# Two-layer transformer trunk with a recurrent mixer and latent attention

A Trainium2 kernel in Tile, and a series of changes to it. Each change is traced through the code, then its result is given.

The kernel carries 256 tokens of width 2048 through a first layer with a recurrent mixer and MLP and a second layer with latent attention and MLP, both modulated by columns held in `mods`. Weights are loaded by DMA into `raw`, split by `hilo` into a high and a low F32R part, and multiplied in three PE products that accumulate in PSUM banks. In the first stage a loop over four column blocks `cb` forms shifted inputs, runs the low-rank products and builds `V` by adding one partial product per block. The recurrent stage is made of generators: up to `LONG` copies of `rwkv_tile` step together while `project_rk` or `out_start` is advanced between the steps. Tile derives all semaphores and slot waits from the traced accesses, so the order in which the generators are advanced fixes the order of first writes within each tag.

## The inputs

The reference program's inputs, by name, type and shape:

~~~text
x: float32 [1, 256, 2048]
c: float32 [1, 2048]
positions: int32 [1, 256]
ada_w: float32 [2, 2048, 12288]
ada_b: float32 [2, 12288]
norm_g: float32 [2, 4, 2048]
mlp_up: float32 [2, 2048, 8192]
mlp_down: float32 [2, 8192, 2048]
rw_mu: float32 [1, 6, 2048]
rw_rkv: float32 [1, 3, 2048, 2048]
rw_w0: float32 [1, 2048]
rw_w1: float32 [1, 2048, 96]
rw_w2: float32 [1, 96, 2048]
rw_a0: float32 [1, 2048]
rw_a1: float32 [1, 2048, 96]
rw_a2: float32 [1, 96, 2048]
rw_g1: float32 [1, 2048, 256]
rw_g2: float32 [1, 256, 2048]
rw_kk: float32 [1, 2048]
rw_ka: float32 [1, 2048]
rw_rk: float32 [1, 32, 64]
rw_lnx: float32 [1, 2, 2048]
rw_o: float32 [1, 2048, 2048]
mla_dq: float32 [1, 2048, 512]
mla_qnorm: float32 [1, 512]
mla_uq: float32 [1, 512, 16, 192]
mla_o: float32 [1, 2048, 2048]
kv_in_g: float32 [2048]
kv_down: float32 [2048, 576]
kv_norm: float32 [512]
kv_uk: float32 [512, 16, 128]
kv_uv: float32 [512, 16, 128]
~~~

## The kernel

This version passes the check below. Parts that the changes do not touch are left out, as marked.

~~~python
import math
from itertools import chain
from contextlib import ExitStack, nullcontext
import numpy as np
import concourse.bass as bass
import concourse.tile as tile
from concourse import mybir
from concourse._compat import with_exitstack
from concourse.masks import make_identity
F32 = mybir.dt.float32
F32R = mybir.dt.float32r
I32 = mybir.dt.int32
AF = mybir.ActivationFunctionType
ALU = mybir.AluOpType
AX = mybir.AxisListType
PSUM = bass.MemoryType.PSUM
P = 128
D = 2048
KT = D // P
T = 256
F = 4 * D
DL = 96
GL = 256
QH = 16
NB = 4
C_LORA = 512
ROPE = 64
EPS = 1e-6
GN_EPS = 64e-5
STAGGER = 9
XV = 2
RATE_R = 0.85
RATE_T = 0.75
PACE = 2.5
RATE_M = 0.68
RATE_L = 0.25
RATE_H = 1.0
RATE_O = 1.0
KO = 12
LONG = 3
WB = 2
WB_MLP = 4
WB_MLA = 4
MORE_MLP = 3
MORE_MLA = 0
EARLY = 3
KAPPA = 0.5 * math.exp(-0.5)
SCALE = (128 + 64) ** -0.5
NEG = -3.0e38
ADA_LATER = [(0, 2), (0, 3), (0, 4), (0, 5)] + [(1, m) for m in range(6)]
COLS = {}
def _cols():
    at = 0
    for name, n in (
        ("norm_g", 128), ("ada_b", 192), ("mu", 96), ("kk", 16), ("ka", 16), ("rk", 16),
        ("ln0", 16), ("ln1", 16), ("kv_in_g", 16), ("kv_norm", 4), ("qnorm", 4), ("c", 16),
    ):
        COLS[name] = at
        at += n
    return at
NCOLS = _cols()
@with_exitstack
def trunk_kernel(ctx: ExitStack, tc: tile.TileContext, a, out, dbg=None):
    nc = tc.nc
    PE, DVE, ACT, POOL, SP = nc.tensor, nc.vector, nc.scalar, nc.gpsimd, nc.sync
    def pool(stack, name, bufs, **kw):
        return stack.enter_context(tc.tile_pool(name=name, bufs=bufs, reuse_waits="tile", **kw))
# ... lines 68 to 72 left out
    def splits(stack, n):
        split["hi"] = split["lo"] = pool(stack, "split", n)
        split["more"] = None
    def psum(stack, **n):
        banks.clear()
        for k, b in n.items():
            banks[k] = pool(stack, f"ps_{k}", b, space=PSUM)
    def pbank(name="pjt"):
        return banks["pj"].tile([P, 512], F32, tag="pj", name=name)
    def rbank(name="rwt"):
        return banks["rw"].tile([P, 512], F32, tag="rw", name=name)
    ident = cp.tile([P, P], F32, name="ident")
    make_identity(nc, ident)
    ones = cp.tile([P, 1], F32, name="ones")
    POOL.memset(ones, 1.0)
    pcol = cp.tile([P, NCOLS], F32, name="pcol")
    SP.dma_start(pcol, a["pcols"])
    def col(name, i):
        c0 = COLS[name] + i
        return pcol[:, c0 : c0 + 1]
    def cols(name, i, n):
        c0 = COLS[name] + i
        return pcol[:, c0 : c0 + n]
    kc = cp.tile([P, 3 * P + 2 + 2 + 8 + 64], F32, name="kc")
# ... lines 97 to 106 left out
    def rsqrt(x, n, tag, scale=1.0):
        y = sp.tile([P, n], F32, tag=tag + "y", name="rsy")
        DVE.tensor_scalar(y.bitcast(I32), x.bitcast(I32), -0.5, float(SEED), ALU.mult, ALU.add)
        t = sp.tile([P, n], F32, tag=tag + "t", name="rst")
        u = sp.tile([P, n], F32, tag=tag + "u", name="rsu")
        def xyy():
            if n == 1:
                DVE.scalar_tensor_tensor(t, y, x, y, ALU.mult, ALU.mult)
            else:
                DVE.tensor_mul(t, y, y)
                DVE.tensor_mul(t, t, x)
        xyy()
        DVE.scalar_tensor_tensor(y, t, -C1, y, ALU.add, ALU.mult)
        xyy()
        a_, g_ = C0 * C0, -C0 * scale
        DVE.tensor_scalar(u, t, 0.375 * a_ * a_ * g_, -1.25 * a_ * g_, ALU.mult, ALU.add)
        DVE.tensor_mul(u, u, t)
        DVE.scalar_tensor_tensor(y, u, 1.875 * g_, y, ALU.add, ALU.mult)
        return y
    def hilo(hi, lo, x):
        ACT.copy(hi, x)
        return DVE.tensor_sub(lo, x, hi.bitcast(F32))
    room_for = [None]
    def load(src, n=2048, ahead=False):
        raw = room_for[0]() if room_for[0] else None
        if raw is not None:
            SP.dma_start(raw[:, :n], src)
            return raw
        more = split.get("more")
        if more and not ahead:
            split["turn"] += 1
        raw = (more if more and not ahead and split["turn"] > EARLY else wp).tile([P, 2048], F32, tag="raw", name="raw")
        SP.dma_start(raw[:, :n], src)
        return raw
    ada_it = [iter(())]
    rate = [0.0]
    due = [0.0]
    def pump(n):
        due[0] += n
        while due[0] >= 1:
            due[0] -= 1
            if next(ada_it[0], 0) == 0:
                return
    def unit(src, n=2048, part=1024, room=None):
        raw = load(src, n)
        parts = []
        for c0 in range(0, n, part):
# ... lines 154 to 156 left out
            else:
                hi = split["hi"].tile([P, 1024], F32R, tag="whi", name="whi")
                lo = split["lo"].tile([P, 1024], F32R, tag="wlo", name="wlo")
            hilo(hi[:, :m], lo[:, :m], raw[:, c0 : c0 + m])
            parts.append((hi, lo))
            pump(rate[0])
        return parts
    def mm3(ps, lh, ll, rh, rl, start, stop):
        PE.matmul(ps, lh, rh, start=start, stop=False)
        PE.matmul(ps, lh, rl, start=False, stop=False)
        PE.matmul(ps, ll, rh, start=False, stop=stop)
    def mm3w(ps, wh, wl, xh, xl, start, stop):
        PE.matmul(ps, wh, xh, start=start, stop=False)
        PE.matmul(ps, wh, xl, start=False, stop=False)
        PE.matmul(ps, wl, xh, start=False, stop=stop)
    def up_unit(src, x2, ps):
        for half, (hi, lo) in enumerate(unit(src)):
            for j in range(8):
                kt = half * 8 + j
                s = slice(j * P, (j + 1) * P)
                PE.matmul(ps, hi[:, s], x2[:, kt].rearrange("p e t -> p (e t)"), start=(kt == 0), stop=False)
                PE.matmul(ps[:, T:], lo[:, s], x2[:, kt, 0, :], start=False, stop=(kt == KT - 1))
    def down_units(srcs, xh, xl, pss, kts, stop=True):
        n = len(kts)
        at = 0
        for src in srcs:
            for hi, lo in unit(src):
                for j in range(2):
                    kt = kts[at]
                    s = slice(j * 512, (j + 1) * 512)
                    for t in range(2):
                        q = slice(t * P, (t + 1) * P)
                        mm3(pss[t], xh[:, kt, q], xl[:, kt, q], hi[:, s], lo[:, s], at == 0, stop and at == n - 1)
                    at += 1
    def part_products(ps, t, kt, part, xh, xl, start, stop):
        q = slice(t * P, (t + 1) * P)
        hi, lo, at = part
        s = slice(at * 512, at * 512 + 512)
        mm3(ps, xh[:, kt, q], xl[:, kt, q], hi[:, s], lo[:, s], start, stop)
    def down_halves(srcs, xh, xl, pss, kts, first):
        parts = [p_ for src in srcs for p_ in unit(src)]
        with tc.manual_schedule(engines={mybir.EngineType.PE}):
            for t in range(2):
                for at, kt in enumerate(kts):
                    part_products(pss[t], t, kt, (*parts[at // 2], at % 2), xh, xl, first and at == 0, at == len(kts) - 1)
    cact = cp.tile([P, KT], F32, name="cact")
    ce = cp.tile([P, KT], F32, name="ce")
# ... lines 204 to 207 left out
    sel = cp.tile([P, 1], F32, name="sel")
    SP.dma_start(sel, a["sel"])
    mods = {}
    for l in range(2):
        for m in range(6):
            mods[l, m] = cp.tile([P, KT], F32, name=f"mod{l}{m}")
    def mod_cols(l, m, cb, acc):
        ps = banks["ad"].tile([P, 512], F32, tag="ad", name="modc")
        for j in range(4):
            PE.matmul(ps[:, j : j + 1], acc[:, j * P : (j + 1) * P], sel, start=True, stop=True)
        kt = cb * 4
        DVE.tensor_add(mods[l, m][:, kt : kt + 4], ps[:, 0:4], cols("ada_b", (l * 6 + m) * KT + kt, 4))
    last_ada = [None]
    def ada_pe(l, m, cb, c32, pool):
        ps = banks["ad"].tile([P, 512], F32, tag="ad", name="adap")
        for g in range(4):
# ... lines 224 to 229 left out
            if g == 3:
                acc = pool.tile([P, 512], F32, tag="adap", name="adap", bufs=1)
# ... lines 232 to 237 left out
    def ada_steps(crow):
        for at, (l, m) in enumerate(ADA_LATER):
            part = sp.tile([P, KT, 2], F32, tag="adpart", name="adpart")
# ... lines 241 to 254 left out
    def settle():
        rate[0] = 0.0
        if half_done[0]:
            next(ada_it[0])
    def need(*lm):
        while not done.issuperset(lm):
            next(ada_it[0])
    def gate_rows(l, m, g):
        gc = sp.tile([P, KT], F32, tag="gc", name="gc")
        DVE.tensor_mul(gc, mods[l, m], cols("norm_g", (l * 4 + g) * KT, KT))
        for n in range(4):
            ps = rbank("grow")
            for j in range(4):
                kt = n * 4 + j
                PE.matmul(ps[:, j * P : (j + 1) * P], gc[:, kt : kt + 1].broadcast_to([P, P]), ident,
                          start=True, stop=True)
            yield n, ps
    def scale_cols(l, m, g, name):
        t = cp.tile([P, KT], F32, name=name)
        return t
    crow = pool(ctx, "crow", 1).tile([P, D], F32, name="crow")
    ap_ = pool(ctx, "ap", 1)
    def big(name):
        return ap_.tile([P, 2, D], F32, tag="big", name=name)
    def sums(tag, n, width, eps=EPS):
        ss = sp.tile([P, 2, n + 1], F32, tag=tag, name=tag)
        POOL.memset(ss[:, :, n : n + 1], width * eps)
        return ss
    def rstd(ss, t, width, tag):
        v = sp.tile([P, 1], F32, tag=tag + "v", name="rrv")
        DVE.tensor_reduce(v, ss[:, t, :], AX.X, ALU.add)
        return rsqrt(v, 1, tag, math.sqrt(width))
    x_in = a["x"].rearrange("(t p) d -> p t d", p=P)
    junk_p = [None]
    def square_sum(x, dst):
        j = junk_p[0].tile([P, 1024], mybir.dt.bfloat16, tag="junk", name="junk", bufs=1)
        ACT.activation(j[:, : x.shape[-1]], x, AF.Square, accum_out=dst)
    with ExitStack() as s0:
        sps, sz = (s0.enter_context(ExitStack()) for _ in range(2))
        psum(sps, pv=4, lr=2, rw=1, ad=1)
        splits(s0, WB)
        p1 = pool(s0, "p1", 1)
        XS = []
        xs0 = p1.tile([P, 4, 4, T], F32R, tag="xs0", name="xs")
        def xs_at(w, z, kt):
            return XS[kt // 4][:, 2 * w + z, kt % 4, :]
        with ExitStack() as s1:
# ... lines 302 to 306 left out
            V = big("V")
            spots, spot_at = [], [0]
            def spot():
                b_ = max(len(XS), 1)
                at = spot_at[0] % (3 + 2 * (4 - b_))
                spot_at[0] += 1
                if at < 3:
                    return None
                if not spots:
                    b_ += (at - 3) // 2
                    t_ = p1.tile([P, 2, 2048], F32, tag=f"xs{b_}", name="early")
                    spots.extend([t_[:, 0], t_[:, 1]])
                return spots.pop(0)
            room_for[0] = spot
            c32 = p3.tile([P, KT, 32], F32, name="c32", bufs=1)
            DVE.tensor_copy(c32, cact.unsqueeze(2).broadcast_to([P, KT, 32]))
            for n in range(4):
                ps = banks["pv"].tile([P, 512], F32, tag="pv", name="crows")
                for j in range(4):
                    kt = n * 4 + j
                    PE.matmul(ps[:, j * P : (j + 1) * P], cact[:, kt : kt + 1].broadcast_to([P, P]), ident, start=True, stop=True)
                ACT.copy(crow[:, n * 512 : (n + 1) * 512], ps)
            for _ in ada_pe(0, 1, 0, c32, p3):
                pass
            x = p2.tile([P, 2, D], F32, name="x")
            for t in range(2):
# ... lines 333 to 339 left out
            A = cp.tile([P, KT], F32, name="A0")
            lr = [banks["lr"].tile([P, 512], F32, tag="lr", name=f"lr{z}") for z in range(2)]
            zero = p3.tile([P, 1], F32R, name="zero", bufs=1)
# ... lines 343 to 347 left out
            zf = p3.tile([P, 2 * T], F32, name="zf", bufs=1)
            lw_un = {}
            for _ in ada_pe(0, 0, 0, c32, p3):
                pass
            first_done = last_ada[0]
            xsv = {}
            def value_part(cb, n):
                pss = [banks["pv"].tile([P, 512], F32, tag="pv", name=f"pv{t}") for t in range(2)]
                down_units([a["wv"][n, cb]], *xsv[cb], pss, list(range(4)))
                for t in range(2):
                    v = V[:, t, n * 512 : (n + 1) * 512]
                    if cb == 0:
                        ACT.copy(v, pss[t])
                    else:
                        DVE.tensor_add(v, pss[t], v)
            for cb in range(4):
                for z, n in (("lwa", 8 * DL), ("lg1", 1024)):
                    raw = load(a[z][cb], n)
                    lw_un[z] = [p3.tile([P, n], F32R, tag=z + "hl"[e], name=z, bufs=1) for e in range(2)]
                    hilo(*lw_un[z], raw[:, :n])
                at = iter(())
                if cb < 3:
                    at = chain(ada_pe(0, 1, cb + 1, c32, p3), ada_pe(0, 0, cb + 1, c32, p3))
                ks = slice(cb * 4, cb * 4 + 4)
                xsv[cb] = [p3.tile([P, 4, T], F32R, tag=f"xsv{z}", name="xsv", bufs=XV) for z in range(2)]
                XS.append(p1.tile([P, 4, 4, T], F32R, tag=f"xs{cb}", name="xs") if cb else xs0)
                spots.clear()
                spot_at[0] = 0
                DVE.scalar_tensor_tensor(A[:, ks], mods[0, 1][:, ks], 1.0, cols("norm_g", cb * 4, 4), ALU.add, ALU.mult)
                for kt in range(cb * 4, cb * 4 + 4):
                    if cb and kt % 4:
                        value_part(cb - 1, kt % 4)
                    next(at, 0)
                    next(at, 0)
                    ps = rbank("trx")
                    with tc.issue_after(first_done) if cb == 0 else nullcontext():
                        for t in range(2):
                            PE.transpose(ps[:, t * P : (t + 1) * P], x[:, t, kt * P : (kt + 1) * P], ident)
                    h = p6.tile([P, T + 1], F32, tag="h", name="h")
                    POOL.memset(h[:, 0:1], 0.0)
                    ACT.activation(h[:, 1:], ps[:, :T], AF.Identity, scale=A[:, kt : kt + 1], bias=mods[0, 0][:, kt : kt + 1])
                    d = p6.tile([P, T], F32, tag="d", name="d")
                    DVE.tensor_sub(d, h[:, :T], h[:, 1:])
                    for j in (3, 4, 5, 2, 0, 1):
                        xs = p6.tile([P, T], F32, tag="xs", name="xs")
                        DVE.scalar_tensor_tensor(xs, d, col("mu", j * KT + kt), h[:, 1:], ALU.mult, ALU.add)
                        if j >= 3:
                            hi = p6.tile([P, T], F32R, tag="xlh", name="xlh")
                            lo = p6.tile([P, T], F32R, tag="xll", name="xll")
                        elif j == 2:
                            hi, lo = (z[:, kt - cb * 4, :] for z in xsv[cb])
                        else:
                            hi, lo = xs_at(j, 0, kt), xs_at(j, 1, kt)
                        hilo(hi, lo, xs)
                        if j == 3 or j == 4:
                            q = (kt % 4) * 2 * DL + (j - 3) * DL
                            wh, wl = lw_un["lwa"]
                            mm3w((pw if j == 3 else pa)[:DL], wh[:, q : q + DL], wl[:, q : q + DL], hi, lo, False, False)
                        elif j == 5:
                            q = (kt % 4) * 256
                            wh, wl = lw_un["lg1"]
                            for g in range(2):
                                mm3w(pg[g], wh[:, q + g * P : q + g * P + P], wl[:, q + g * P : q + g * P + P], hi, lo, False, False)
                value_part(cb, 0)
            for z in range(2):
                PE.matmul(lr[z], zero.broadcast_to([P, P]), zero.broadcast_to([P, 512]), start=False, stop=True)
# ... lines 414 to 416 left out
            zw_h = pz.tile([P, T], F32R, name="zwh")
            zw_l = pz.tile([P, T], F32R, name="zwl")
            za_h = pz.tile([P, T], F32R, name="zah")
            za_l = pz.tile([P, T], F32R, name="zal")
            sg_h = pz.tile([P, 2, T], F32R, name="sgh")
            sg_l = pz.tile([P, 2, T], F32R, name="sgl")
# ... lines 423 to 427 left out
            for g in range(2):
                gt = p3.tile([P, T], F32, tag="gt", name="gt")
                ACT.activation(gt, pg[g], AF.Tanh, scale=0.5)
                DVE.tensor_scalar(gt, gt, 0.5, 0.5, ALU.mult, ALU.add)
                hilo(sg_h[:, g, :], sg_l[:, g, :], gt)
            for n in range(1, 4):
                value_part(3, n)
        if dbg:
            dbg("V", V)
        sps.close()
        ada_it[0] = ada_steps(crow)
        with ExitStack() as s2:
# ... lines 440 to 443 left out
            kah = p4.tile([P, KT], F32, name="kah")
            kac = p4.tile([P, KT], F32, name="kac")
            DVE.tensor_scalar(kah, cols("ka", 0, KT), 0.5, None, ALU.mult)
            DVE.tensor_scalar(kac, cols("ka", 0, KT), -0.5, 1.0, ALU.mult, ALU.add)
            def tmp(tag, shape=(T,), bufs=1, dt=F32):
                return p5.tile([P, *shape], dt, tag=tag, name=tag, bufs=bufs)
            def v3(x):
                return x.rearrange("p (c t) -> p c t", c=2)
            rks = {}
            rate[0] = RATE_R
            Tts = []
            for j in range(LONG):
                Tt = p4.tile([P, 4, P], F32, name=f"Tt{j}")
                POOL.memset(Tt, 0.0)
                Tts.append(Tt)
            def project_rk(i):
                ps = banks["rk"].tile([P, 512], F32, tag="rk", name="rk")
                res = []
                for w, name in enumerate(("wr", "wk")):
                    raw = load(a[name][i])
                    o = slice(w * T, (w + 1) * T)
                    for half in range(2):
                        hi = split["hi"].tile([P, 1024], F32R, tag="whi", name="whi")
                        lo = split["lo"].tile([P, 1024], F32R, tag="wlo", name="wlo")
                        hilo(hi, lo, raw[:, half * 1024 : half * 1024 + 1024])
                        pump(rate[0])
                        for j in range(8):
                            kt = half * 8 + j
                            s = slice(j * P, (j + 1) * P)
                            mm3w(ps[:, o], hi[:, s], lo[:, s], xs_at(w, 0, kt), xs_at(w, 1, kt), kt == 0, kt == KT - 1)
                            if j % 2:
                                yield
                    res.append(tmp("rk"[w] + "S"))
                    ACT.copy(res[w], ps[:, o])
                rks[i] = res
            def rwkv_tile(i):
                K1 = DL + 1
                def tbank(name, k):
                    return banks[k].tile([P, 512], F32, tag=k, name=name)
# ... lines 483 to 500 left out
                ACT.activation(v3(pinv), cum[:, :, 1:], AF.Exp, scale=KAPPA)
                sc = tmp("sc", (2,), LONG)
                ACT.activation(sc[:, 0:1], cum[:, 1, 0:1], AF.Exp, scale=KAPPA)
                pf = cum
# ... lines 505 to 514 left out
                for c in range(2):
                    PE.matmul(st[:, 2 * c : 2 * c + 2], sq[:, c * P : (c + 1) * P], bo2, start=True, stop=True)
                rinv = tmp("rinv", (4,), LONG)
                DVE.tensor_scalar(rinv, st[:, 0:4], 1e-24, None, ALU.max)
                DVE.reciprocal(rinv, rinv)
                AR = tmp("AR", (2, 2, P), LONG)
# ... lines 521 to 530 left out
                DVE.tensor_mul(kt_, k_, t1)
                rb = tmp("rb", bufs=LONG)
                DVE.scalar_tensor_tensor(rb, r_, col("rk", i), kt_, ALU.mult, ALU.mult)
                DVE.tensor_mul(kt_, kt_, pinv)
                yield
                def matrices(lhs, M):
# ... lines 537 to 542 left out
                    for h in range(2):
                        if M is MB:
                            for c in range(2):
                                ACT.activation(M[:, h, c, :, :].rearrange("p x t -> p (x t)"), pm[h][:, c * T : (c + 1) * T],
                                               AF.Copy, scale=rinv[:, 2 * c + h : 2 * c + h + 1])
                        else:
                            ACT.copy(M[:, h].rearrange("p c x t -> p (c x t)"), pm[h])
                        POOL.affine_select(out=M[:, h], in_=M[:, h], pattern=[[0, 2], [1, 2], [1, P]], compare_op=ALU.is_ge,
                                           fill=0.0, base=-1, channel_multiplier=-1)
                MB = tmp("MB", (2, 2, 2, P), LONG)
                matrices(bt, MB)
                def At(m):
                    return MB[:, m // 2, m % 2, 0, :]
                yield
                tr = tbank("tr", "rb")
                PE.transpose(tr[:, :P], bt[:, 0:P], ident)
                PE.transpose(tr[:, P:T], kt_[:, 0:P], ident)
                bk = tmp("bk", bufs=2)
                for h in range(2):
# ... lines 562 to 574 left out
                for z in range(2):
                    Z = tmp("Z", (2, 192), 2)
                    Zs.append(Z)
                    dg = Dg[:, 2 * z : 2 * z + 2, :]
                    DVE.tensor_tensor(Z[:, :, 0:128].rearrange("p m (j i) -> p m j i", j=8),
# ... lines 580 to 589 left out
                MK = tmp("MK", (2, 2, 2, P), 2)
                matrices(kt_, MK)
                yield
                X = tmp("X", (4, 16), 2)
                ACT.copy(X, dlt)
                xt = tmp("xt", (4, 16))
                for j in range(15):
                    n = 15 - j
                    o = j * 16 + j + 1 if j < 8 else 128 + (j - 8) * 8 + j - 7
                    DVE.tensor_tensor(xt[:, :, :n], ar[:, :, o : o + n], X[:, :, j : j + 1].broadcast_to([P, 4, n]), ALU.mult)
                    DVE.tensor_add(X[:, :, j + 1 :], X[:, :, j + 1 :], xt[:, :, :n])
# ... lines 601 to 629 left out
                W = tmp("W", (4, 32))
# ... lines 631 to 664 left out
                for m_ in range(4):
                    PE.transpose(pT[lo, m_ * 64 : m_ * 64 + 64], Tt[lo, m_, lo], ident[lo, lo])
                T64 = tmp("T64", (4, 64))
                ACT.copy(T64[lo], pT[lo, :T].rearrange("p (m t) -> p m t", m=4))
# ... lines 669 to 680 left out
                S = tmp("S", (P,), 2)
                POOL.memset(S, 0.0)
                py = banks["py"].tile([P, 512], F32, tag="py", name="py")
                for c in range(2):
# ... lines 685 to 697 left out
                    U = tmp("U", (P,), 2)
                    ACT.copy(U, pu[:, :P])
                    yield
                    if c == 0:
                        psS = tbank("psS", "rb")
                        for h in range(2):
# ... lines 704 to 707 left out
                            ACT.activation(S[q, q], psS[q, :64], AF.Copy, scale=sc[q, 1:2])
                    else:
                        PE.matmul(py[:, P:T], AR[:, c, 1, :], S, start=True, stop=False)
                    for h in range(2):
# ... lines 712 to 714 left out
                        PE.matmul(o, MB[:, h, c, 1, :], U[:, q], start=(c == 0), stop=False)
                        PE.matmul(o, MK[:, h, c, 1, :], vs, start=False, stop=(c == 0 or h == 1))
                    if c == 0:
                        yield
# ... lines 719 to 724 left out
                for c in range(2):
                    PE.transpose(tr[:, c * P : (c + 1) * P], V[:, c, i * P : (i + 1) * P], ident)
                vT = tmp("pinv")
                ACT.copy(vT, tr[:, :T])
# ... lines 729 to 741 left out
                for c in range(2):
                    PE.transpose(yt[:, c * P : (c + 1) * P], yc[:, c * P : (c + 1) * P], ident)
                PE.matmul(yt[:, T:], bo, rb, start=True, stop=True)
                bv = tmp("th")
# ... lines 746 to 748 left out
            def out_start():
                for i in range(KO):
                    split_o(i)
                    yield
                for n in range(4):
                    pss = [banks[k].tile([P, 512], F32, tag=k, name="pos") for k in ("rk", "mm")]
                    for g in range(KO // 4):
                        for half, (hi, lo) in enumerate(unit(a["wo"][n, g])):
                            for j in range(2):
                                kt = g * 4 + half * 2 + j
                                s = slice(j * 512, (j + 1) * 512)
                                for t in range(2):
                                    q = slice(t * P, (t + 1) * P)
                                    mm3(pss[t], o_h[:, kt, q], o_l[:, kt, q], hi[:, s], lo[:, s], kt == 0, kt == KO - 1)
                                    yield
                    for t in range(2):
                        ACT.copy(yo[:, t, n * 512 : (n + 1) * 512], pss[t])
            def split_o(i):
                hilo(v3(o_h[:, i, :]), v3(o_l[:, i, :]), oT[:, :, i * P : (i + 1) * P])
            for _ in project_rk(0):
                pass
            flying, nxt, steps = [], 0, 0
            fill, owed, pace = iter(()), 0.0, 16 / STAGGER
            while nxt < KT or flying:
                if nxt < KT and len(flying) < LONG and steps >= STAGGER * nxt:
                    for _ in fill:
                        pass
                    flying.append(rwkv_tile(nxt))
                    nxt += 1
                    if nxt < KT:
                        fill = project_rk(nxt)
                    else:
                        o_h = p1.tile([P, KT, T], F32R, tag="xs0", name="oh")
                        o_l = p1.tile([P, KT, T], F32R, tag="xs1", name="ol")
                        yo = p1.tile([P, KT, T], F32R, tag="xs2", name="yo").bitcast(F32).rearrange(
                            "p (t k) c -> p t (k c)", t=2)
                        fill, pace = out_start(), PACE
                        rate[0] = RATE_T
                steps += 1
                for g_ in list(flying):
                    if next(g_, 0) == 0:
                        flying.remove(g_)
                owed += pace if flying else 48
                while owed >= 1:
                    owed -= 1
                    next(fill, 0)
            for _ in fill:
                pass
            for i in range(KO, KT):
                split_o(i)
            if dbg:
                dbg("oT", oT)
        sz.close()
        with ExitStack() as s3:
# ... lines 803 to 807 left out
            G0 = p1.tile([P, KT, T], F32R, tag="xs3", name="G0").bitcast(F32).rearrange("p k c -> p (k c)")
            split["more"] = pool(s3, "more", 3)
            split["turn"] = EARLY
            class Residual:
                def __init__(self, x, G, yG):
                    self.x, self.G, self.yG = x, G, yG
                    self.ss = sums("ss", 4, D)
                    self.xs = sums("ssx", 2, D)
                def block(self, t, n, ps, more):
                    s = slice(n * 512, (n + 1) * 512)
                    y = ps
                    if more:
                        y = self.yG[:, t, s]
                        DVE.tensor_add(y, ps, y)
                    square_sum(y, self.ss[:, t, n : n + 1])
                    DVE.tensor_mul(self.yG[:, t, s], y, self.G[:, s])
                def update(self, t, then=None):
                    rs = rstd(self.ss, t, D, "rn")
                    w = 512 if then else 1024
                    for n in range(D // w):
                        s = slice(n * w, (n + 1) * w)
                        DVE.scalar_tensor_tensor(self.x[:, t, s], self.yG[:, t, s], rs, self.x[:, t, s], ALU.mult, ALU.add)
                        if then:
                            then(t, s)
                        else:
                            square_sum(self.x[:, t, s], self.xs[:, t, n : n + 1])
                def last(self, n, pss, more):
                    self.block(0, n, pss[0], more)
                    self.update(0)
                    self.block(1, n, pss[1], more)
                    rs = [rstd(self.xs, 0, D, "rx0")]
                    self.update(1)
                    rs.append(rstd(self.xs, 1, D, "rx1"))
                    return rs
            def proj_tail(w, xh, xl, x, l, m, g, G, yG, kts=list(range(KT))):
                r = Residual(x, G, yG)
                for n in range(4):
                    k = ("pj", "sc" if "sc" in banks else "pj")[n % 2]
                    pss = [banks[k].tile([P, 512], F32, tag=k, name=f"po{t}") for t in range(2)]
                    srcs = [w[n, k] for k in range(kts[0] // 4, 4)]
                    if n < 3:
                        down_units(srcs, xh, xl, pss, kts)
                    else:
                        at = max(len(srcs) - split["keep"], 0)
                        down_units(srcs[:at], xh, xl, pss, kts[: 4 * at], False)
                        down_halves(srcs[at:], xh, xl, pss, kts[4 * at :], at == 0)
                    if n == 0:
                        need((l, m))
# ... lines 856 to 866 left out
            settle()
            rx = proj_tail(a["wo"], o_h, o_l, xr, 0, 2, 1, G0, yo, list(range(KO, KT)))
    x = xr
    if dbg:
        dbg("x1", x)
    def transposes(lhs, rhs, g, k="rw"):
        ps = banks[k].tile([P, 512], F32, tag=k, name="trt")
        for j in range(4):
            kt = g * 4 + j
            PE.matmul(ps[:, j * P : (j + 1) * P], lhs[:, kt * P : (kt + 1) * P], rhs, start=True, stop=True)
        return ps
    def affine4(t, g, ps, sc, bi, hi, lo, tp):
        q, ks = slice(t * P, (t + 1) * P), slice(g * 4, g * 4 + 4)
        h = tp.tile([P, 4, P], F32, tag="hc", name="hc", bufs=2)
        for j in range(4):
            o, kt = slice(j * P, (j + 1) * P), g * 4 + j
            s, b = sc[:, kt : kt + 1], None if bi is None else bi[:, kt : kt + 1]
            if j % 2 == t:
                DVE.tensor_scalar(h[:, j, :], ps[:, o], s, b, ALU.mult, ALU.bypass if bi is None else ALU.add)
            elif bi is None:
                ACT.activation(h[:, j, :], ps[:, o], AF.Copy, scale=s)
            else:
                ACT.activation(h[:, j, :], ps[:, o], AF.Identity, scale=s, bias=b)
        hilo(hi[:, ks, q], lo[:, ks, q], h)
    def to_channels(xn, sc, bi, hi, lo, tp, tags=("rw",), kts=range(KT)):
        for kt in kts:
            k = tags[kt % len(tags)]
            ps = banks[k].tile([P, 512], F32, tag=k, name="trx")
            for t in range(2):
                PE.transpose(ps[:, t * P : (t + 1) * P], xn[:, t, kt * P : (kt + 1) * P], ident)
            h = tp.tile([P, 2, T], F32, tag="hc", name="hc", bufs=2)[:, 0, :]
            s, b = sc[:, kt : kt + 1], None if bi is None else bi[:, kt : kt + 1]
            if kt % 4 == 3:
                DVE.tensor_scalar(h, ps[:, :T], s, b, ALU.mult, ALU.bypass if bi is None else ALU.add)
            elif bi is None:
                ACT.activation(h, ps[:, :T], AF.Copy, scale=s)
            else:
                ACT.activation(h, ps[:, :T], AF.Identity, scale=s, bias=b)
            hold[0] = hilo(hi[:, kt, :], lo[:, kt, :], h).ins
    def mod_scale(l, m, g):
        need((l, m - 1), (l, m))
        A = cp.tile([P, KT], F32, name=f"A{l}{m}")
        DVE.scalar_tensor_tensor(A, mods[l, m], 1.0, cols("norm_g", (l * 4 + g) * KT, KT), ALU.add, ALU.mult)
        return A
    def mlp(l, x, rx, ada_rate, aside=None):
        with ExitStack() as s:
# ... lines 913 to 916 left out
            ya = mp.tile([P, 2, D], F32, name="ya")
# ... lines 918 to 923 left out
            def relu2(g, j, ps):
                uh, ul = us[g]
                u = m2.tile([P, T], F32, tag="u", name="u")
                ACT.copy(u, ps[:, T:])
                DVE.tensor_add(u, ps[:, :T], u)
                q = m2.tile([P, T], F32, tag="q", name="q", bufs=1)
                DVE.scalar_tensor_tensor(q, u, 0.0, u, ALU.max, ALU.mult)
                return hilo(uh[:, j, :], ul[:, j, :], q).ins
            def spare():
                z = "uu"[len(spares) % 2] + "hl"[len(spares) % 2]
                spares.append(m2.tile([P, 2, 1024], F32R, tag=z, name="spare"))
                return spares[-1][:, 0], spares[-1][:, 1]
            spares = []
            def begin():
                A = mod_scale(l, 4, 2)
                parts = [p_ for k in range(2) for p_ in unit(a["up0"][l, k])]
                us[0] = [m2.tile([P, 8, T], F32R, tag="u" + z, name="u" + z) for z in "hl"]
                pss = [pbank("pup") for t in range(2)]
                trs = {}
                def turn(t, gs):
                    if 0 in gs:
                        dg[t] = mh.tile([P, P], F32, tag="dg", name="dg", bufs=2)
                        turned.append(DVE.tensor_scalar(dg[t], ident, rx[t], None, ALU.mult).ins)
                    for g in gs:
                        trs[t, g] = transposes(x[:, t, :], dg[t], g)
                def products(t, g):
                    for kt in range(4 * g, 4 * g + 4):
                        part_products(pss[t], t, kt, (*parts[kt // 2], kt % 2), hh, hl, kt == 0, kt == KT - 1)
# ... lines 952 to 965 left out
                for t in range(2):
                    u = mh.tile([P, 512], F32, tag="hc", name="u0", bufs=2)
# ... lines 968 to 975 left out
            h2 = m3.tile([P, KT, 2, T], F32R, tag="h2", name="h2")
            hh, hl = h2[:, :, 0, :], h2[:, :, 1, :]
            begin()
            def up(g):
                if g:
                    us[g] = [m2.tile([P, 8, T], F32R, tag="u" + z, name="u" + z) for z in "hl"]
                for j in range(0 if g else 4, 8):
                    if g == 0 and j == 7:
                        rate[0] = ada_rate
                        hold[0] = made
                    ps = pbank("pup")
                    up_unit(a["up"][l, g * 8 + j], h2, ps)
                    made = relu2(g, j, ps)
            def down(g):
                uh, ul = us.pop(g)
                last = g == 7
                if last:
                    need((l, 5))
                    G = m2.tile([P, D], F32, tag="uh", name="G")
# ... lines 995 to 1018 left out
                    def store(t, s):
                        SP.dma_start(out.rearrange("(t p) d -> p t d", p=P)[:, t, s], x[:, t, s])
# ... lines 1021 to 1031 left out
    def rotary_tables():
        posi = cp.tile([P, 2], I32, name="posi")
        SP.dma_start(posi, a["pos"])
        posf = cp.tile([P, 2], F32, name="posf")
        DVE.tensor_copy(posf, posi)
        freq = cp.tile([P, 32], F32, name="freq")
        SP.dma_start(freq, a["freq"])
        ang = cp.tile([P, 2, 2, 32], F32, name="ang")
# ... lines 1040 to 1045 left out
        MAGIC = 12582912.0
        nt = cp.tile([P, 2, 2, 32], F32, name="nt")
# ... lines 1048 to 1055 left out
        PI = float(np.nextafter(np.float32(math.pi), np.float32(0)))
        DVE.tensor_scalar(ang, ang, PI, -PI, ALU.min, ALU.max)
        ACT.activation(cs.rearrange("p w t f -> p (w t f)"), ang.rearrange("p w t f -> p (w t f)"), AF.Sin)
    cs = cp.tile([P, 2, 2, 32], F32, name="cs")
# ... lines 1060 to 1063 left out
    with ExitStack() as s4:
        psum(s4, pj=2, rw=2, sc=2, po=2)
        qa = pool(s4, "qa", 1)
        o_h = qa.tile([P, KT, T], F32R, name="o1h")
        o_l = qa.tile([P, KT, T], F32R, name="o1l")
        ckcq = qa.tile([P, 4, 4, T], F32R, tag="ckcq", name="ckcq")
# ... lines 1070 to 1077 left out
        def rope(dst, src, t, H):
            co = cs[:, 0, t, :].unsqueeze(1).broadcast_to([P, H, 32])
            si = cs[:, 1, t, :].unsqueeze(1).broadcast_to([P, H, 32])
            tab = q2.tile([P, 2, 8, 32], F32, tag="rope", name="rope")
# ... lines 1082 to 1089 left out
        krT = qs.tile([P, T], F32, name="krT")
        if True:
            xn = qv.tile([P, 2, D], F32, tag="xv", name="xn1")
            hsh = o_h
            hsl = o_l
            def latent(pss, gname, dst):
                ss = sums("ssl", 1, C_LORA)
                cn = q2.tile([P, 2, 512], F32, tag="cn", name="cn")
# ... lines 1098 to 1101 left out
                for j in range(4):
# ... lines 1103 to 1105 left out
                    h = q2.tile([P, 2, T], F32, tag="hc", name="hc", bufs=2)[:, 0, :]
                    ACT.activation(h, ps[:, :T], AF.Copy, scale=col(gname, j))
                    hilo(dst[0][:, j, :], dst[1][:, j, :], h)
            def down_part(src, xh, xl, pss, k):
                for half, (hi, lo) in enumerate(unit(src)):
                    for j in range(2):
                        kt = k * 4 + half * 2 + j
                        s = slice(j * 512, (j + 1) * 512)
                        for t in range(2):
                            q = slice(t * P, (t + 1) * P)
                            mm3(pss[t], xh[:, kt, q], xl[:, kt, q], hi[:, s], lo[:, s], kt == 0, kt == KT - 1)
            def pair(k):
                return [banks[k].tile([P, 512], F32, tag=k, name=f"pl{t}") for t in range(2)]
            pc = pair("pj")
            spares = []
            def spare_part():
                if not spares:
                    for z in "hl":
                        room = q0.tile([P, 4, 1024], F32R, tag="h" + z, name="spare")
                        spares.extend([(room[:, 0], room[:, 1]), (room[:, 2], room[:, 3])])
                return spares.pop(0)
            parts = [p_ for k in range(2) for p_ in unit(a["kvd"][k])]
            trs, dg, turned = {}, {}, []
            def turn(t, gs):
                if 0 in gs:
                    dg[t] = q2.tile([P, P], F32, tag="dg", name="dg", bufs=2)
                    turned.append(DVE.tensor_scalar(dg[t], ident, rx[t], None, ALU.mult).ins)
                for g in gs:
                    trs[t, g] = transposes(x[:, t, :], dg[t], g, ("rw", "sc", "po")[g % 3])
            def products(t, g):
                for kt in range(4 * g, 4 * g + 4):
                    part_products(pc[t], t, kt, (*parts[kt // 2], kt % 2), hsh, hsl, kt == 0, kt == KT - 1)
# ... lines 1138 to 1154 left out
            hh = q0.tile([P, KT, T], F32R, tag="hh", name="h1h")
            hl = q0.tile([P, KT, T], F32R, tag="hl", name="h1l")
# ... lines 1157 to 1163 left out
            pk_ = banks["po"].tile([P, 512], F32, tag="po", name="pkr")
# ... lines 1165 to 1168 left out
            kc_ = q2.tile([64, T], F32, tag="kq", name="kc_", bufs=2)
# ... lines 1170 to 1174 left out
            kr = q2.tile([P, 2, P], F32, tag="kr", name="kr")
# ... lines 1176 to 1182 left out
        V1 = qv.tile([P, 2, D], F32, tag="xv", name="V1")
        qrT = q0.tile([P, 8, T], F32, tag="hh", name="qrT")
        def value(n):
            pss = pair(("pj", "sc")[n % 2])
            down_units([a["uv"][n]], ckT[0], ckT[1], pss, list(range(4)))
            for t in range(2):
                ACT.copy(V1[:, t, n * 512 : (n + 1) * 512], pss[t])
        def rotary_query(n):
            pss = pair(("pj", "sc")[n % 2])
            down_units([a["uqr"][n]], cqT[0], cqT[1], pss, list(range(4)))
            qr = q2.tile([P, 2, 512], F32, tag="cn", name="qr")
            for t in range(2):
                rope(qr[:, t, :].rearrange("p (h d) -> p h d", h=8), pss[t].rearrange("p (h d) -> p h d", h=8), t, 8)
            for j in range(4):
                ps = rbank("trq")
                for t in range(2):
                    PE.transpose(ps[:, t * P : (t + 1) * P], qr[:, t, j * P : (j + 1) * P], ident)
                ACT.copy(qrT[:, n * 4 + j, :], ps[:, :T])
# ... lines 1201 to 1205 left out
        dmask = qs.tile([P, P], F32, name="dmask")
        SP.dma_start(dmask, a["dmask"])
        def head(h, ku, qu):
# ... lines 1209 to 1215 left out
            kq = q2.tile([P, 512], F32, tag="kq", name="kq", bufs=2)
            ACT.copy(kq, pkq)
            rp = slice((h % 2) * 64, (h % 2) * 64 + 64)
            psc = banks["sc"].tile([P, 512], F32, tag="sc", name="psc")
# ... lines 1220 to 1227 left out
            mx = qs.tile([P, 2], F32, tag="mx", name="mx", bufs=2)
# ... lines 1229 to 1231 left out
            pr = q2.tile([P, 3 * P], F32, tag=("cn", "rope")[h % 2], name="pr")
            sm = qs.tile([P, 2], F32, tag="sm", name="sm", bufs=2)
# ... lines 1234 to 1243 left out
            pt = q3.tile([P, 3 * P], F32, tag="pt", name="pt")
            ACT.copy(pt, ppt[:, : 3 * P])
            po = banks["po"].tile([P, 512], F32, tag="po", name="po")
# ... lines 1247 to 1260 left out
        G1 = qv.tile([P, 2, D], F32, tag="xv", name="G1")[:, 0, :]
        rx = proj_tail(a["mo"], o_h, o_l, x, 1, 2, 1, G1, qa.tile([P, 2, D], F32, tag="ckcq", name="yG1"))
# ... lines 1263 to 1265 left out
def _up(w, kt):
    K, N = w.shape
    return np.ascontiguousarray(w.reshape(kt, P, N // P, P).transpose(2, 1, 0, 3)).reshape(N // P, P, kt * P)
def _down(w):
    K, N = w.shape
    return np.ascontiguousarray(w.reshape(K // 512, 4, P, N // 512, 512).transpose(3, 0, 2, 1, 4)).reshape(N // 512, K // 512, P, 2048)
# ... lines 1272 to 1288 left out
    def cl(v):
        return np.asarray(v).reshape(-1, P).T
# ... lines 1291 to 1326 left out
    def heads(w):
        return np.ascontiguousarray(w.reshape(4, P, 4, 4, P).transpose(2, 1, 3, 0, 4)).reshape(4, P, 2048)
# ... lines 1329 to 1335 left out
def kernel(**inputs):
# ... lines 1337 to 1340 left out
    for name, v in layouts(**{k: np.asarray(v) for k, v in inputs.items()}).items():
        v = np.ascontiguousarray(v)
        arrays[f"in_{name}_dram"] = v
        args[name] = nc.dram_tensor(f"in_{name}_dram", v.shape, mybir.dt.from_np(v.dtype), kind="ExternalInput").ap()
    out = nc.dram_tensor("out_0_dram", (T, D), F32, kind="ExternalOutput").ap()
# ... lines 1346 to 1350 left out
~~~

## The check

Each version is built for the chip and then run in the instruction-level simulator with its race detector on. The run must end, and the outputs must be finite and agree with the reference within bounds. A version can fail by a data race (a PSUM bank conflict among them), a semaphore race, a deadlock, NaN or inf, wrong values, a read of memory that it has not written, or a refusal by the build. The simulator fills memory that was never written with NaN and refuses most reads of bytes that still belong to an earlier tile. Tile gives a tile its slot at its first write; tiles of one tag take their slots in the order in which the code first writes them, while other ready work may be reordered; a deadlock over slots is found when the kernel is built.

## Change 1, to the kernel above

~~~diff
--- before.py
+++ after.py
@@ -32,6 +32,7 @@
 RATE_R = 0.85
 RATE_T = 0.75
 PACE = 2.5
+LEAN = (6, 3, 3, 3, 5, 2, 4, 6, 0)
 RATE_M = 0.68
 RATE_L = 0.25
 RATE_H = 1.0
@@ -471,8 +472,7 @@
                             kt = half * 8 + j
                             s = slice(j * P, (j + 1) * P)
                             mm3w(ps[:, o], hi[:, s], lo[:, s], xs_at(w, 0, kt), xs_at(w, 1, kt), kt == 0, kt == KT - 1)
-                            if j % 2:
-                                yield
+                            yield
                     res.append(tmp("rk"[w] + "S"))
                     ACT.copy(res[w], ps[:, o])
                 rks[i] = res
~~~

The change adds an unused constant `LEAN` and makes `project_rk` yield after every `kt` product instead of after every second one, with `pace` kept at `16 / STAGGER`. Two things are to be checked: whether `rks[nxt]` is filled before `rwkv_tile(nxt)` reads it, and whether the new interleaving lets every slot of the `whi`, `wlo`, `rk`, `rS` and `kS` tags be freed before its next first write.

`project_rk` sets `rks[i] = res` when its generator ends, now after 32 yields: 2 weights, 2 halves, 8 products. Nine steps add 16 to `owed`, so with starts nine steps apart about half of the `next` calls are left over. `for _ in fill:` runs these before `flying.append(rwkv_tile(nxt))`, and the body of `rwkv_tile` first runs in the later `for g_ in list(flying):`. `project_rk(0)` is run out before the loop. So `rks[nxt]` is set at every start.

A `whi`/`wlo` pair of `project_rk` is read by eight `mm3w`, all traced before the `hilo` of its own next pair, and `WB` gives two slots. The `rk` bank of a call is last read by the `kS` copy, traced before `fill = project_rk(nxt)` makes the next call.

`rS` and `kS` have one buffer each. The `rS` copy now needs a seventeenth `next` instead of a ninth, so against the reader `rwkv_tile(i)` both copies come no earlier than in the kernel above; its printed read of `r_`, into `rb`, stands before its first printed `yield`. The `rS` and `kS` waits point back to work traced earlier, and no circle forms.

Verdict: it passes the check.

Result: the version passed the check.

## Change 2, to the kernel above

~~~diff
--- before.py
+++ after.py
@@ -32,6 +32,7 @@
 RATE_R = 0.85
 RATE_T = 0.75
 PACE = 2.5
+LEAN = (6, 3, 3, 3, 5, 2, 4, 6, 0)
 RATE_M = 0.68
 RATE_L = 0.25
 RATE_H = 1.0
@@ -430,7 +431,7 @@
                 ACT.activation(gt, pg[g], AF.Tanh, scale=0.5)
                 DVE.tensor_scalar(gt, gt, 0.5, 0.5, ALU.mult, ALU.add)
                 hilo(sg_h[:, g, :], sg_l[:, g, :], gt)
-            for n in range(1, 4):
+            for n in range(4):
                 value_part(3, n)
         if dbg:
             dbg("V", V)
@@ -768,11 +769,12 @@
             for _ in project_rk(0):
                 pass
             flying, nxt, steps = [], 0, 0
-            fill, owed, pace = iter(()), 0.0, 16 / STAGGER
+            fill, owed, pace = iter(()), 0.0, 0
             while nxt < KT or flying:
                 if nxt < KT and len(flying) < LONG and steps >= STAGGER * nxt:
-                    for _ in fill:
-                        pass
+                    with nullcontext() if pace else tc.manual_schedule(engines={mybir.EngineType.PE}):
+                        for _ in fill:
+                            pass
                     flying.append(rwkv_tile(nxt))
                     nxt += 1
                     if nxt < KT:
@@ -784,14 +786,15 @@
                             "p (t k) c -> p t (k c)", t=2)
                         fill, pace = out_start(), PACE
                         rate[0] = RATE_T
+                with nullcontext() if pace else tc.manual_schedule(engines={mybir.EngineType.PE}):
+                    for g_ in list(flying):
+                        if next(g_, 0) == 0:
+                            flying.remove(g_)
+                    owed += (pace or LEAN[steps % STAGGER]) if flying else 48
+                    while owed >= 1:
+                        owed -= 1
+                        next(fill, 0)
                 steps += 1
-                for g_ in list(flying):
-                    if next(g_, 0) == 0:
-                        flying.remove(g_)
-                owed += pace if flying else 48
-                while owed >= 1:
-                    owed -= 1
-                    next(fill, 0)
             for _ in fill:
                 pass
             for i in range(KO, KT):
~~~

The change runs the closing `value_part(3, n)` loop over `range(4)`, paces `fill` by `LEAN`, and puts the steps before `out_start` under `tc.manual_schedule` for PE. Two things are to be checked: whether each block of `V` receives each `cb` contribution exactly once, and whether the traced PE order of `rwkv_tile` and `project_rk` lets every awaited slot be freed.

In the `cb` loop, `value_part(cb - 1, kt % 4)` serves blocks 1 to 3 of `V` for `cb` 0, 1 and 2, and the closing loop adds their `cb` 3: four contributions each. Block 0 is served by `value_part(cb, 0)` at the end of every `cb` trip, so it already holds all four when the closing loop starts. With `range(4)` that loop calls `value_part(3, 0)` again. Since `cb` is 3, it takes `DVE.tensor_add(v, pss[t], v)`, and `xsv[3]` is still live, as it is for the calls with `n` 1 to 3. `V[:, t, 0:512]` therefore holds the `cb` 3 product twice, in both halves `t`.

`LEAN` sums to 32 and `project_rk` has 16 yields, so a `fill` started at a multiple of `STAGGER` ends in the fifth of nine steps, and in any case `for _ in fill:` sets `rks[nxt]` in time. Each `whi` pair of `project_rk` is read by products traced before its own next pair is written. The manual order binds PE alone and changes when products run, never which are summed.

`rwkv_tile(i)` for `i` 0 to 3 transposes these columns through `V[:, c, i * P : (i + 1) * P]`, so finite but wrong values reach the output.

Verdict: it gives wrong values.

Result: the version gave wrong values.

~~~text
output 0 (1, 256, 2048): relative error 1.476e-01 (under 2e-2 is asked for); farthest at (0, 122, 887): -2.1030526161193848 for -4.554882049560547
~~~

## Change 3, to the kernel above

~~~diff
--- before.py
+++ after.py
@@ -375,14 +375,9 @@
                 spot_at[0] = 0
                 DVE.scalar_tensor_tensor(A[:, ks], mods[0, 1][:, ks], 1.0, cols("norm_g", cb * 4, 4), ALU.add, ALU.mult)
                 for kt in range(cb * 4, cb * 4 + 4):
-                    if cb and kt % 4:
-                        value_part(cb - 1, kt % 4)
-                    next(at, 0)
-                    next(at, 0)
                     ps = rbank("trx")
-                    with tc.issue_after(first_done) if cb == 0 else nullcontext():
-                        for t in range(2):
-                            PE.transpose(ps[:, t * P : (t + 1) * P], x[:, t, kt * P : (kt + 1) * P], ident)
+                    for t in range(2):
+                        PE.transpose(ps[:, t * P : (t + 1) * P], x[:, t, kt * P : (kt + 1) * P], ident)
                     h = p6.tile([P, T + 1], F32, tag="h", name="h")
                     POOL.memset(h[:, 0:1], 0.0)
                     ACT.activation(h[:, 1:], ps[:, :T], AF.Identity, scale=A[:, kt : kt + 1], bias=mods[0, 0][:, kt : kt + 1])
~~~

The change removes, from the `kt` loop, the `value_part(cb - 1, kt % 4)` call, the two `next(at, 0)` calls and the `tc.issue_after(first_done)` context around the transposes. Two things are to be checked: whether every block of `V` is written and holds all four `cb` contributions, and whether the `mods[0, 1]` and `mods[0, 0]` columns are written before `A` and the `h` activation read them.

The calls that remain are `value_part(cb, 0)` in each `cb` trip and `value_part(3, n)` for `n` 1 to 3. Block 0 of `V` gets its `ACT.copy` for `cb` 0 and three additions. Blocks 1 to 3 are first touched with `cb` 3, whose branch `DVE.tensor_add(v, pss[t], v)` reads columns 512 to 2047 that nothing has written. That is one fault, but it needs `xsv[3]`, which comes only out of the last `cb` trip.

`mod_cols` writes four columns of `mods[l, m]`, starting at `kt = cb * 4`. Before the loop `ada_pe(0, 1, 0, c32, p3)` and `ada_pe(0, 0, 0, c32, p3)` are run out, covering columns 0 to 3. The other column blocks sit in the generators chained into `at`, and without `next(at, 0)` their bodies never run; `ADA_LATER` holds neither (0, 0) nor (0, 1).

At `cb` 1 the `DVE.scalar_tensor_tensor(A[:, ks], mods[0, 1][:, ks], ...)` reads columns 4 to 7 of `mods[0, 1]`, never written. The `h` activation, which reads `mods[0, 0]` there, takes this `A` as its scale and comes after, so `mods[0, 1]` is met first.

Verdict: it reads memory that it has not written, or goes out of bounds.

Result: the version read memory that it had not written, or went out of bounds.

~~~text
RuntimeError: Attempt to read data for sbuf tensor mod01_84 (id: 14) accessed memory that's uninitialized
~~~
